# Order of plain, shared and direct steps in the eight steady-state FFN gate/up blocks

A Trainium2 kernel in Tile, reviewed for correctness before it was run.

## The reference

~~~python
import jax, jax.numpy as jnp
from jax import lax
import numpy as np
D_MODEL = 2048
BATCH = 1
SEQ = 256
DEPTH = 1
D_MIX = D_MODEL
D_LRU = D_MIX // 2
D_RET = D_MIX - D_LRU
LRU_BLOCKS = 8
LRU_BLOCK_W = D_LRU // LRU_BLOCKS
CONV_W = 4
LRU_C = 8.0
RET_HEADS = 8
RET_HD = D_RET // RET_HEADS
CHUNK = 128
ROPE_BASE = 10000.0
D_FF = ((8 * D_MODEL + 3 * 256 - 1) // (3 * 256)) * 256
EPS = 1e-6
SPLITS = (D_LRU, 2 * D_LRU, 2 * D_LRU + D_RET, 2 * D_LRU + 2 * D_RET, 2 * D_LRU + 3 * D_RET)
D_IN = 2 * D_LRU + 4 * D_RET
kernel_name = "hymba_rglru_retention_hybrid"
def rmsnorm(x, w):
    xf = x.astype(jnp.float32)
    y = xf * lax.rsqrt(jnp.mean(xf * xf, axis=-1, keepdims=True) + EPS)
    return (y * w.astype(jnp.float32)).astype(x.dtype)
def causal_depthwise_conv(x, w, b):
    S = x.shape[1]
    xp = jnp.pad(x, ((0, 0), (CONV_W - 1, 0), (0, 0)))
    y = b
    for tap in range(CONV_W):
        y = y + xp[:, tap:tap + S, :] * w[tap]
    return y
def rg_lru(u, wa, ba, wx, bx, lam):
    B, S, _ = u.shape
    uf = u.astype(jnp.float32)
    ub = uf.reshape(B, S, LRU_BLOCKS, LRU_BLOCK_W)
    r = jax.nn.sigmoid(jnp.einsum('bsnc,ncd->bsnd', ub, wa.astype(jnp.float32)).reshape(B, S, D_LRU) + ba)
    i = jax.nn.sigmoid(jnp.einsum('bsnc,ncd->bsnd', ub, wx.astype(jnp.float32)).reshape(B, S, D_LRU) + bx)
    log_a = LRU_C * r * jax.nn.log_sigmoid(lam.astype(jnp.float32))
    a = jnp.exp(log_a)
    b = jnp.sqrt(-jnp.expm1(2.0 * log_a)) * (i * uf)
    def combine(left, right):
        a1, b1 = left
        a2, b2 = right
        return a1 * a2, a2 * b1 + b2
    _, h = lax.associative_scan(combine, (a, b), axis=1)
    return h.astype(u.dtype)
def rope(t, cos, sin):
    half = t.shape[-1] // 2
    t1, t2 = t[..., :half], t[..., half:]
    c = cos[None, :, None, :]
    s = sin[None, :, None, :]
    return jnp.concatenate([t1 * c - t2 * s, t1 * s + t2 * c], axis=-1)
def retention(q, k, v, g, gn_w):
    B, S, _ = q.shape
    H, Dh, C = RET_HEADS, RET_HD, CHUNK
    N = S // C
    f32 = jnp.float32
    pos = jnp.arange(S, dtype=f32)
    inv_freq = ROPE_BASE ** (-jnp.arange(0, Dh, 2, dtype=f32) / Dh)
    ang = pos[:, None] * inv_freq[None, :]
    cos, sin = jnp.cos(ang), jnp.sin(ang)
    qh = rope(q.astype(f32).reshape(B, S, H, Dh), cos, sin)
    kh = rope(k.astype(f32).reshape(B, S, H, Dh), cos, sin) * (Dh ** -0.5)
    vh = v.astype(f32).reshape(B, S, H, Dh)
    qc = qh.reshape(B, N, C, H, Dh)
    kc = kh.reshape(B, N, C, H, Dh)
    vc = vh.reshape(B, N, C, H, Dh)
    log_gamma = jnp.log1p(-jnp.exp2(-5.0 - jnp.arange(H, dtype=f32)))
    idx = jnp.arange(C)
    diff = idx[:, None] - idx[None, :]
    causal = diff >= 0
    decay = jnp.where(causal[None], jnp.exp(log_gamma[:, None, None] * jnp.where(causal, diff, 0)[None].astype(f32)), 0.0)
    scores = jnp.einsum('bnqhd,bnkhd->bnhqk', qc, kc) * decay[None, None]
    inner = jnp.einsum('bnhqk,bnkhe->bnqhe', scores, vc)
    zeta = jnp.exp(log_gamma[None, :] * (C - 1 - idx).astype(f32)[:, None])
    kv = jnp.einsum('bnkhd,bnkhe->bnhde', kc * zeta[:, :, None], vc)
    chunk_decay = jnp.exp(log_gamma * C)[:, None, None]
    def step(R, kv_n):
        return R * chunk_decay + kv_n, R
    _, R_prev = lax.scan(step, jnp.zeros((B, H, Dh, Dh), f32), jnp.moveaxis(kv, 1, 0))
    R_prev = jnp.moveaxis(R_prev, 0, 1)
    xi = jnp.exp(log_gamma[None, :] * (idx + 1).astype(f32)[:, None])
    cross = jnp.einsum('bnqhd,bnhde->bnqhe', qc * xi[:, :, None], R_prev)
    o = (inner + cross).reshape(B, S, H, Dh)
    mu = jnp.mean(o, axis=-1, keepdims=True)
    var = jnp.mean(jnp.square(o - mu), axis=-1, keepdims=True)
    on = ((o - mu) * lax.rsqrt(var + EPS)).reshape(B, S, D_RET) * gn_w.astype(f32)
    return (jax.nn.silu(g.astype(f32)) * on).astype(q.dtype)
def setup_inputs(seed: int = 0) -> dict:
    key = jax.random.key(seed)
    ks = jax.random.split(key, 20)
    f32 = jnp.float32
    def nrm(k, shape, scale):
        return jax.random.normal(k, shape, f32) * scale
    u = jax.random.uniform(ks[8], (DEPTH, D_LRU), f32, 0.9, 0.999)
    s = u ** (1.0 / LRU_C)
    lru_lambda = jnp.log(s) - jnp.log1p(-s)
    return {
        "x": nrm(ks[0], (BATCH, SEQ, D_MODEL), 1.0),
        "ln1_w": 1.0 + nrm(ks[1], (DEPTH, D_MODEL), 0.02),
        "w_in": nrm(ks[2], (DEPTH, D_MODEL, D_IN), D_MODEL ** -0.5),
        "conv_w": nrm(ks[3], (DEPTH, CONV_W, D_LRU), CONV_W ** -0.5),
        "conv_b": nrm(ks[4], (DEPTH, D_LRU), 0.01),
        "gate_a_w": nrm(ks[5], (DEPTH, LRU_BLOCKS, LRU_BLOCK_W, LRU_BLOCK_W), LRU_BLOCK_W ** -0.5),
        "gate_a_b": nrm(ks[6], (DEPTH, D_LRU), 0.01),
        "gate_x_w": nrm(ks[7], (DEPTH, LRU_BLOCKS, LRU_BLOCK_W, LRU_BLOCK_W), LRU_BLOCK_W ** -0.5),
        "gate_x_b": nrm(ks[9], (DEPTH, D_LRU), 0.01),
        "lru_lambda": lru_lambda,
        "ret_gn_w": 1.0 + nrm(ks[10], (DEPTH, D_RET), 0.02),
        "w_out": nrm(ks[11], (DEPTH, D_MIX, D_MODEL), D_MIX ** -0.5),
        "ln2_w": 1.0 + nrm(ks[12], (DEPTH, D_MODEL), 0.02),
        "w_ffn_gate": nrm(ks[13], (DEPTH, D_MODEL, D_FF), D_MODEL ** -0.5),
        "w_ffn_up": nrm(ks[14], (DEPTH, D_MODEL, D_FF), D_MODEL ** -0.5),
        "w_ffn_down": nrm(ks[15], (DEPTH, D_FF, D_MODEL), D_FF ** -0.5),
        "final_norm_w": 1.0 + nrm(ks[16], (D_MODEL,), 0.02),
    }
def reference(x, ln1_w, w_in, conv_w, conv_b, gate_a_w, gate_a_b, gate_x_w, gate_x_b,
              lru_lambda, ret_gn_w, w_out, ln2_w, w_ffn_gate, w_ffn_up, w_ffn_down, final_norm_w):
    h = x
    for l in range(DEPTH):
        u = rmsnorm(h, ln1_w[l])
        proj = jnp.einsum('bsd,de->bse', u, w_in[l])
        lru_x, lru_g, q, k, v, ret_g = jnp.split(proj, SPLITS, axis=-1)
        lru_x = causal_depthwise_conv(lru_x, conv_w[l], conv_b[l])
        y_lru = rg_lru(lru_x, gate_a_w[l], gate_a_b[l], gate_x_w[l], gate_x_b[l], lru_lambda[l])
        y_lru = y_lru * jax.nn.gelu(lru_g)
        y_ret = retention(q, k, v, ret_g, ret_gn_w[l])
        y = jnp.concatenate([y_lru, y_ret], axis=-1)
        h = h + jnp.einsum('bse,ed->bsd', y, w_out[l])
        u = rmsnorm(h, ln2_w[l])
        ff = jax.nn.silu(jnp.einsum('bsd,df->bsf', u, w_ffn_gate[l])) * jnp.einsum('bsd,df->bsf', u, w_ffn_up[l])
        h = h + jnp.einsum('bsf,fd->bsd', ff, w_ffn_down[l])
    return rmsnorm(h, final_norm_w)
_drawn_inputs = setup_inputs
def setup_inputs(seed=0):
    import zlib
    import numpy as np
    out = dict(_drawn_inputs(seed))
    spreads = {}
    factors = {'ln1_w': 2.929,
     'conv_b': 9.048,
     'gate_a_b': 64.0,
     'gate_x_b': 64.0,
     'ret_gn_w': 6.952,
     'ln2_w': 4.275,
     'final_norm_w': 8.456}
    for name, (base, spread) in spreads.items():
        noise = np.random.default_rng([zlib.crc32(name.encode()), seed]).standard_normal(out[name].shape)
        drawn = base * np.exp(spread * noise) if base else spread * noise
        out[name] = __import__('jax').numpy.asarray(drawn.astype(out[name].dtype))
    for name, factor in factors.items():
        out[name] = (out[name] * factor).astype(out[name].dtype)
    return out
~~~

## The kernel before

This version gave wrong values:

~~~text
output 0 (1, 256, 2048): relative error 4.719e-01 (under 2e-2 is asked for); farthest at (0, 101, 1668): 0.6981345415115356 for -20.809659957885742
~~~

Parts that the change does not touch are left out, as marked.

~~~python
import math
from contextlib import ExitStack
import concourse.bass as bass
import concourse.tile as tile
from concourse import mybir
from concourse._compat import with_exitstack
F32 = mybir.dt.float32
F32R = mybir.dt.float32r
AF = mybir.ActivationFunctionType
ALU = mybir.AluOpType
PSUM = bass.MemoryType.PSUM
P = 128
D = 2048
S = 256
KT = D // P
DFF = 5632
FT = DFF // P
NLRU = 8
NH = 8
EPS = 1e-6
TINY = 1e-30
C_LN1, C_LN2, C_CW, C_CB, C_BA, C_BX, C_LAM, C_GN = 0, 16, 32, 64, 72, 80, 88, 96
N_SMALL = 104
SUMMED = ((), (4, 5), (2, 3)) + ((1, 2, 3),) + ((0, 1, 2, 3),) * 9
SUMMED_OUT, SUMMED_FFN = (4, 5), (0, 1, 2, 3)
PLAIN = ((4, 5, 6, 7, 0, 1, 2, 3),) * 2 + (tuple(range(8)),) * 11
STEPS = ("pppspppspp", "ppspdpsdpp", "pdpsdpspspp") + ("pspsdpsdpsdp",) + ("pspsdpsdpsdd",) * 8 + ("psdpsdpsddp",)
EARLY_DOWN = (0, 1, 2)
SUMMED_DOWN = (10, 13, 16, 19), (5, 7, 9, 11, 13, 15, 17)
ORDER_DOWN = (3, 4, 0, 5, 6, 1, 7, 8, 2) + tuple(range(9, 22)), tuple(range(22))
@with_exitstack
def tile_hymba_layer(ctx: ExitStack, tc: tile.TileContext, A: dict, out: bass.AP):
    nc = tc.nc
    v, act, pool, pe = nc.vector, nc.scalar, nc.gpsimd, nc.tensor
    cpool = ctx.enter_context(tc.tile_pool(name="consts", bufs=1))
    apool = ctx.enter_context(tc.tile_pool(name="acts", bufs=60))
    xpool = ctx.enter_context(tc.tile_pool(name="resid", bufs=8))
    rpool = ctx.enter_context(tc.tile_pool(name="raw", bufs=6))
    wpool = ctx.enter_context(tc.tile_pool(name="split", bufs=4))
    early = ctx.enter_context(ExitStack())
    epool = early.enter_context(tc.tile_pool(name="conv", bufs=2))
    tpool = early.enter_context(tc.tile_pool(name="tmp", bufs=6))
    late = []
    pmm = ctx.enter_context(tc.tile_pool(name="pmm", bufs=4, space=PSUM))
    paux = ctx.enter_context(tc.tile_pool(name="paux", bufs=4, space=PSUM))
    counter = [0]
    def nm(s):
        counter[0] += 1
        return f"{s}_{counter[0]}"
    def act_tile(name, dt=F32):
        return apool.tile([P, 512], dt, tag="act", name=nm(name))
    def res_tile(name, dt=F32):
        return xpool.tile([P, 512], dt, tag="xh", name=nm(name))
    def late_tile(name, dt=F32):
        return late[0].tile([P, 512], dt, tag="late", name=nm(name))
    def tmp(name):
        return tpool.tile([P, S], F32, tag="tmp", name=nm(name))
    def bank(name):
        return pmm.tile([P, 512], F32, tag="mm", name=nm(name))
    def aux(name):
        return paux.tile([P, 512], F32, tag="aux", name=nm(name))
    xt = []
    for i in range(KT // 2):
        xt.append(xpool.tile([P, 512], F32, tag="xh", name=f"x_{i}"))
    small = cpool.tile([P, N_SMALL], F32, name="small")
    def xs(k):
        return xt[k // 2][:, (k % 2) * S : (k % 2) * S + S]
    ident = cpool.tile([P, P], F32, name="ident")
    ones = cpool.tile([P, P], F32, name="ones")
    eps_t = cpool.tile([P, 1], F32, name="eps_t")
    v.memset(ones, 1.0)
    v.memset(eps_t, EPS)
    warm = cpool.tile([P, 1], F32, name="warm")
    act.activation(out=warm, in_=eps_t, func=AF.Tanh)
    ps_warm = aux("warm")
    for _ in range(9):
        pe.matmul(ps_warm[:, :P], ones, ones, start=True, stop=True)
    def col(c):
        return small[:, c : c + 1]
    def split(dst_h, dst_l, src):
        act.copy(out=dst_h, in_=src)
        v.tensor_tensor(out=dst_l, in0=src, in1=dst_h.bitcast(F32), op=ALU.subtract)
    class Unit:
        n_loads = 2
        def __init__(self, src, pieces=1, before=None, after=None):
            self.src, self.pieces, self.before, self.after = src, pieces, before, after
            self.h, self.l = [], []
        def load(self, j):
            raw = rpool.tile([P, 1024], F32, tag="raw", name=nm("raw"))
            h = wpool.tile([P, 1024], F32R, tag="wh", name=nm("wh"))
            l = wpool.tile([P, 1024], F32R, tag="wl", name=nm("wl"))
            n = 1024 // self.pieces
            for p in range(self.pieces):
                o = p * n
                nc.sync.dma_start(out=raw[:, o : o + n], in_=self.src[:, j * 1024 + o : j * 1024 + o + n])
                if self.before:
                    self.before(j * self.pieces + p)
            for p in range(self.pieces):
                o = p * n
                split(h[:, o : o + n], l[:, o : o + n], raw[:, o : o + n])
                if self.after:
                    self.after(j * self.pieces + p)
            self.h.append(h)
            self.l.append(l)
        def part(self, k, w, c0, cw):
            o = k * w + c0
            j, o = o // 1024, o % 1024
            return self.h[j][:, o : o + cw], self.l[j][:, o : o + cw]
    halfway = []
    program = []
    def mm_fm1(ps, wh, wl, hl, first, last):
        pe.matmul(ps, wh, hl[:, :S], start=first, stop=False)
        pe.matmul(ps, wh, hl[:, S:], start=False, stop=False)
        pe.matmul(ps, wl, hl[:, :S], start=False, stop=last)
    def mm_tm(ps, hl, t, wh, wl, first, last):
        if isinstance(hl, tuple):
            h, l, o = hl
            ah, al = h[:, o + t * P : o + t * P + P], l[:, o + t * P : o + t * P + P]
        else:
            ah, al = hl[:, t * P : t * P + P], hl[:, S + t * P : S + t * P + P]
        pe.matmul(ps, ah, wh, start=first, stop=False)
        pe.matmul(ps, ah, wl, start=False, stop=False)
        pe.matmul(ps, al, wh, start=False, stop=last)
    def halves(ps, dst):
        act.copy(out=dst, in_=ps[:, S : 2 * S])
        v.tensor_tensor(out=dst, in0=ps[:, :S], in1=dst, op=ALU.add)
    def fm_tile(unit, acts, order, post, room=bank):
        def run():
            ps = room("fm")
            for n in range(0, len(order), 2):
                if n == 8 and halfway:
                    halfway.pop()()
                two = [(*unit.part(k, P, 0, P), acts[k]) for k in order[n : n + 2]]
                for i, (wh, _, hl) in enumerate(two):
                    pe.matmul(ps, wh, hl, start=n + i == 0, stop=False)
                for i, (_, wl, hl) in enumerate(two):
                    pe.matmul(ps[:, :S], wl, hl[:, :S], start=False, stop=n + i == len(order) - 1)
            post(ps)
        program.append(([unit], run))
    def tm_block(units, acts, post, together=1, split=()):
        pieces = [(0, 0, 512)] + [(1, c0, cw) for c0, cw in split or [(0, 512)]]
        ps = {}
        def mm(unit, i, k, piece):
            t, c0, cw = piece
            wh, wl = unit.part(k, 512, c0, cw)
            first, last = i == 0 and k == 0, i == len(units) - 1 and k == 3
            mm_tm(ps[piece][:, c0 : c0 + cw], acts(4 * i + k), t, wh, wl, first, last)
        def chunk(first, group):
            def run():
                if first == 0:
                    for piece in pieces:
                        ps[piece] = bank("tm")
                its = [(unit, first + n, k) for n, unit in enumerate(group) for k in range(4)]
                if first + len(group) < len(units):
                    for it in its:
                        for piece in pieces:
                            mm(*it, piece)
                    return
                for piece in pieces:
                    for it in its:
                        mm(*it, piece)
                    t, c0, cw = piece
                    post(t, ps[piece], c0, cw)
            return run
        n = len(units) - together
        for i in range(n):
            program.append(([units[i]], chunk(i, [units[i]])))
        program.append((units[n:], chunk(n, units[n:])))
    later = []
    def defer(steps, f):
        later.append([steps, f])
    def tick():
        due = []
        for e in later:
            e[0] -= 1
        due = [e for e in later if e[0] <= 0]
        for e in due:
            later.remove(e)
        for e in due:
            e[1]()
    def rsqrt_small(dst, var, scale, n):
        t0 = cpool.tile([P, n], F32, name=nm("rs0"))
        t1 = cpool.tile([P, n], F32, name=nm("rs1"))
        act.activation(out=t1, in_=var, func=AF.Sqrt, scale=scale, bias=eps_t)
        v.tensor_scalar(out=t0, in0=var, scalar1=scale, scalar2=EPS, op0=ALU.mult, op1=ALU.add)
        v.reciprocal(out=t1, in_=t1)
        v.tensor_tensor(out=t0, in0=t0, in1=t1, op=ALU.mult)
        v.tensor_tensor(out=t0, in0=t0, in1=t1, op=ALU.mult)
        v.tensor_scalar(out=t0, in0=t0, scalar1=-0.5, scalar2=1.5, op0=ALU.mult, op1=ALU.add)
        v.tensor_tensor(out=dst, in0=t0, in1=t1, op=ALU.mult)
    def rms_scale(sumsq, r_tok, r_bc, then=None):
        ps = aux("rms")
        for t in range(2):
            pe.matmul(ps[:, 2 * t : 2 * t + 2], sumsq[:, t * P : t * P + P], ones[:, 0:2], start=True, stop=True)
        rsqrt_small(r_tok, ps[:, 0:4:2], 1.0 / D, 2)
        dg = tmp("diag")
        for t in range(2):
            v.tensor_scalar(
                out=dg[:, t * P : t * P + P], in0=ident, scalar1=r_tok[:, t : t + 1], scalar2=None, op0=ALU.mult
            )
        def spread():
            ps2 = aux("rmsb")
            pe.matmul(ps2[:, :S], ones, dg, start=True, stop=True)
            act.copy(out=r_bc, in_=ps2[:, :S])
            if then:
                then()
        halfway.append(spread)
    r1_tok = cpool.tile([P, 2], F32, name="r1_tok")
    r1 = cpool.tile([P, S], F32, name="r1")
    r2_tok = cpool.tile([P, 2], F32, name="r2_tok")
    sumsq = cpool.tile([P, 512], F32, name="sumsq")
    u = [None] * KT
    def make_u(k):
        hl = act_tile("u", F32R)
        act.activation(out=hl[:, :S], in_=xs(k), func=AF.Copy, scale=col(C_LN1 + k))
        v.scalar_tensor_tensor(
            out=hl[:, S:], in0=xs(k), scalar=col(C_LN1 + k), in1=hl[:, :S].bitcast(F32),
            op0=ALU.mult, op1=ALU.subtract,
        )
        u[k] = hl
    def squares():
        for i in range(KT // 2):
            sq = act_tile("sq") if i else sumsq
            act.activation(out=sq, in_=xt[i], func=AF.Square)
            if i:
                pool.tensor_tensor(out=sumsq, in0=sumsq, in1=sq, op=ALU.add)
        pool.tensor_tensor(out=sumsq[:, :S], in0=sumsq[:, :S], in1=sumsq[:, S:], op=ALU.add)
    gw = [None] * 4
    c2 = cpool.tile([P, NLRU], F32, name="c2")
# ... lines 230 to 244 left out
    def lru_decay():
        lam = small[:, C_LAM : C_LAM + NLRU]
        n8 = [P, NLRU]
        al, e, q, s, p = (cpool.tile(n8, F32, name=nm("lam")) for _ in range(5))
# ... lines 249 to 266 left out
    def lru_in(n, ps):
        xe = epool.tile([P, 260], F32, tag="xe", name=nm("xe"))
# ... lines 269 to 334 left out
    cr = cpool.tile([P, S], F32, name="cr")
    sr = cpool.tile([P, S], F32, name="sr")
# ... lines 337 to 375 left out
    def head(h):
# ... lines 377 to 383 left out
        def pv():
# ... lines 385 to 390 left out
            for t in range(2):
# ... lines 392 to 394 left out
                st = epool.tile([P, 6], F32, tag="st", name=nm("st"))
# ... lines 396 to 398 left out
    mv = cpool.tile([P, 16, 2], F32, name="mv")
    gr = cpool.tile([P, 16], F32, name="gr")
    gnh = cpool.tile([P, NH], F32, name="gnh")
    gm = cpool.tile([P, 16], F32, name="gm")
# ... lines 403 to 444 left out
    sq2 = cpool.tile([P, 2, 4], F32, name="sq2")
    v2 = cpool.tile([P, 2], F32, name="v2")
# ... lines 447 to 469 left out
    NB = DFF // 512
    ff = [None] * (FT // 2)
    class Quad:
# ... lines 473 to 477 left out
        def cut(self, names, raw):
# ... lines 479 to 483 left out
            h, l = (wpool.tile([P, 1024], F32R, tag=g, name=nm(g)) for g in ("wh", "wl"))
# ... lines 485 to 487 left out
        def load(self, half):
            r = rpool.tile([P, 1024], F32, tag="raw", name=nm("raw"))
# ... lines 490 to 508 left out
    EIGHT = (
# ... lines 510 to 512 left out
    LAST = tuple(e for c in ("c11", "c21", "c12", "c22") for e in EIGHT if e[0] == c)
    SEVEN = (
# ... lines 515 to 517 left out
    DIRECT = ("c11", "a12", "b21"), ("c21", "a22", "t4"), ("c12", "s4", "b22")
# ... lines 519 to 563 left out
    class Shared(Quad):
        hl = None, None
        def load(self, half):
            r = rpool.tile([P, 1024], F32, tag="raw", name=nm("raw"))
# ... lines 568 to 571 left out
            if half == 0:
                self.ra = r
                h, l = self.hl = [wpool.tile([P, 1024], F32R, tag=g, name=nm(g)) for g in ("wh", "wl")]
# ... lines 575 to 583 left out
    class Direct(Quad):
# ... lines 585 to 588 left out
        def load(self, half):
            r = rpool.tile([P, 1024], F32, tag="raw", name=nm("raw"))
# ... lines 591 to 678 left out
    ssq = cpool.tile([P, 2, 5], F32, name="ssq")
    pre = cpool.tile([P, 2], F32, name="pre")
    m3 = cpool.tile([P, 2], F32, name="m3")
    r3 = cpool.tile([P, 2], F32, name="r3")
    rw3 = cpool.tile([P, 2], F32, name="rw3")
# ... lines 684 to 846 left out
    def swap():
        early.close()
        late.append(ctx.enter_context(tc.tile_pool(name="late", bufs=4)))
    blocks = [Block(d, lambda i, d=d: A["w_out"][8 * d + i], y, out_post(d), STEPS[d], SUMMED[d]) for d in range(2)]
    blocks += [
        Block(2 + j, lambda i, j=j: A["w_gu"][8 * j + i], hh, ffn_post(j), STEPS[2 + j], SUMMED[2 + j])
        for j in range(NB)
    ]
# ... lines 855 to 863 left out
    AHEAD = 3
# ... lines 865 to 901 left out
def kernel(**inputs):
# ... lines 903 to 947 left out
    for name, a in arrays.items():
        a = np.ascontiguousarray(a)
        feed[f"in_{name}"] = a
        aps[name] = nc.dram_tensor(f"in_{name}", a.shape, mybir.dt.from_np(a.dtype), kind="ExternalInput").ap()
    out = nc.dram_tensor("out", (S, D), F32, kind="ExternalOutput").ap()
# ... lines 953 to 957 left out
~~~

## The change

The layer computes its output projection and its FFN gate/up products in blocks of eight weight quads. Some quads go through a seven-product scheme, whose shared products are formed one block ahead and whose direct products are added in the block itself. `STEPS` gives the order in which each block issues plain (`p`), shared (`s`) and direct (`d`) steps. The change makes the eight steady-state blocks a regular `psd` rotation, so that no two direct steps follow each other and the load on the weight splitting and the tensor engine is even.

~~~diff
--- before.py
+++ after.py
@@ -23,9 +23,9 @@
 N_SMALL = 104
 SUMMED = ((), (4, 5), (2, 3)) + ((1, 2, 3),) + ((0, 1, 2, 3),) * 9
 SUMMED_OUT, SUMMED_FFN = (4, 5), (0, 1, 2, 3)
 PLAIN = ((4, 5, 6, 7, 0, 1, 2, 3),) * 2 + (tuple(range(8)),) * 11
-STEPS = ("pppspppspp", "ppspdpsdpp", "pdpsdpspspp") + ("pspsdpsdpsdp",) + ("pspsdpsdpsdd",) * 8 + ("psdpsdpsddp",)
+STEPS = ("pppspppspp", "ppspdpsdpp", "pdpsdpspspp") + ("pspsdpsdpsdp",) + ("psdpsdpsdpsd",) * 8 + ("psdpsdpsddp",)
 EARLY_DOWN = (0, 1, 2)
 SUMMED_DOWN = (10, 13, 16, 19), (5, 7, 9, 11, 13, 15, 17)
 ORDER_DOWN = (3, 4, 0, 5, 6, 1, 7, 8, 2) + tuple(range(9, 22)), tuple(range(22))
 @with_exitstack
~~~

## The check

The check is the build for the chip, then a run in the instruction-level simulator with its race detector on. The run must end, and the outputs must be finite and agree with the reference within bounds. The ways it can end:

A. it passes
B. a data race: two accesses to the same memory (SBUF, PSUM or DRAM) that nothing orders, a PSUM bank conflict among them
C. a semaphore race: a wait that different increments can meet, or an increment or clear that is not ordered with a wait and can change what the wait sees
D. deadlock or hang: instructions wait on each other for ever, whether the build finds the cycle, the simulator stops, or the run times out
E. NaN or inf turns up in an output or on the way
F. wrong values: finite, but they differ from the reference by more than the check allows
G. a read of memory that was never written or still holds another tile's data, or an access out of bounds
H. the build refuses the kernel: no space, an operand or instruction that the hardware rules do not allow, or a check of the builder such as low-precision accumulation
I. the chip stops the program with an error

## The review, before the run

Only one string changes, `"pspsdpsdpsdd"` to `"psdpsdpsdpsd"`, for blocks 4 to 11. The bodies of `Block`, `Shared.load`, `Direct.load` and the posts are not shown. Some points below are therefore inferred from the tables.

**Counts (safe).**
- Both strings have 4 `p`, 4 `s` and 4 `d`.
- `d` matches `len(SUMMED[b])` in every block: 0, 2, 2, 3, then 4.
- `p` matches 8 minus that: 8, 6, 6, 5, then 4.
- `s` matches the next block's summed units: 2, 2, 3, 4, then 4. The last block's 3 match `EARLY_DOWN`.
- No unit is dropped or doubled by the string itself, and blocks still have 12 steps. Block-level spacing for `defer`/`tick` is unchanged.

**Weight buffers (likely safe).** `raw` has 6 slots, and `wh` and `wl` have 4 each. `Shared` takes its pair at half 0 and holds `self.ra` until half 1. The neighbours in the new string are `ps`, `sd` and `dp`. All of them already occur in `"psdpsdpsddp"`, so no new pattern of held slots appears. Tile orders slot reuse.

**PSUM (4 `mm` plus 4 `aux` banks).** The first `p` stays at index 0 and the first `s` at index 1. The first claim on banks after the previous block's evacuation is therefore the same. A new slot cycle is unlikely. Tile serialises same-bank accesses of two engines within a tile and makes every semaphore here, so a data or semaphore race is unlikely.

**Shared sums before the next block.** The last `s` moves from index 9 to 10, leaving one step behind it instead of two. Every other block leaves at least two. If the combination follows the last `s` directly, its data dependencies keep it correct. If it is queued with `defer(steps, f)`, the shorter tail could move it past the next block's first `p`. This makes the change riskier, not safer.

**What ends a block.** `LAST` regroups the eight plain products by bank, so a final plain step can finish `c11`, `c21`, `c12` and `c22` in turn. Blocks 0, 1, 2, 3 and 12 all end in `p`; block 12 even ends `ddp`. Only the eight edited blocks end in `d`, both before and after. `DIRECT` touches `c11`, `c21` and `c12`, never `c22`. If evacuation hangs on the last plain step, the direct products after it miss the result: two per block before, one now.

**Does this repair the known error?** The starting version has relative error 0.47, with a worst miss of about 21. That size suggests error spread over the whole output rather than a few bad columns. It is far too large for rounding in the hi/lo split.

As a rough estimate, one missing direct step disturbs `c12` and `c21` by about 4/16 of their energy, because `s4` and `t4` are four-term sums. Two missing steps in 8 of 11 FFN blocks give a final relative error near 0.5. One missing step still gives roughly 0.35, far over 2e-2.

If the cause lies elsewhere, such as in signs, activation sums, the down projection or the posts, reordering equal counts does not touch it. Accumulation order only changes rounding.

The old local patterns also survive elsewhere. Block 3 keeps the prefix `pspsd`, block 12 keeps an interior `dd`, and the edited blocks still end in `d`. For the edit to cure the error, the fault must be specific to two direct steps closing a block. No visible line shows that.

**Other outcomes.** Shapes, dtypes and allocations are unchanged, and the earlier version built and ran to finite values. A build refusal, NaN or unwritten read is therefore improbable.

**Least trusted place:** the end of blocks 4 to 11, where a direct step closes the accumulation and only one step follows the last shared step.

Chances: A 37%, B 1%, C 1%, D 5%, E 1%, F 52%, G 2%, H 1%, I 0%.

Forecast: F.

## The result

The version gave wrong values.

~~~text
output 0 (1, 256, 2048): relative error 3.420e-01 (under 2e-2 is asked for); farthest at (0, 0, 1449): -13.540690422058105 for 1.5353825092315674
~~~

## The repair

A later version passed the same check. Against the failing version:

~~~diff
--- before.py
+++ after.py
@@ -15,24 +15,24 @@
 KT = D // P
 DFF = 5632
 FT = DFF // P
 NLRU = 8
 NH = 8
 EPS = 1e-6
 TINY = 1e-30
 C_LN1, C_LN2, C_CW, C_CB, C_BA, C_BX, C_LAM, C_GN = 0, 16, 32, 64, 72, 80, 88, 96
 N_SMALL = 104
-SUMMED = ((), (4, 5), (2, 3)) + ((1, 2, 3),) + ((0, 1, 2, 3),) * 9
+SUMMED = ((), (4, 5), (2, 3)) + ((1, 2, 3), (0, 1, 2, 3)) * 4 + ((1, 2, 3), (1, 2, 3))
 SUMMED_OUT, SUMMED_FFN = (4, 5), (0, 1, 2, 3)
 PLAIN = ((4, 5, 6, 7, 0, 1, 2, 3),) * 2 + (tuple(range(8)),) * 11
-STEPS = ("pppspppspp", "ppspdpsdpp", "pdpsdpspspp") + ("pspsdpsdpsdp",) + ("psdpsdpsdpsd",) * 8 + ("psdpsdpsddp",)
+STEPS = ("pppspppspp", "ppspdpsdpp", "pdpsdpspspp") + ("pspsdpsdpsdp", "psdpsdpsddp") * 4 + ("psdpsdpsdpp", "psdpsdpsdpp")
 EARLY_DOWN = (0, 1, 2)
-SUMMED_DOWN = (10, 13, 16, 19), (5, 7, 9, 11, 13, 15, 17)
+SUMMED_DOWN = (9, 12, 14, 16, 18), (5, 7, 9, 11, 13, 15, 17)
 ORDER_DOWN = (3, 4, 0, 5, 6, 1, 7, 8, 2) + tuple(range(9, 22)), tuple(range(22))
 @with_exitstack
 def tile_hymba_layer(ctx: ExitStack, tc: tile.TileContext, A: dict, out: bass.AP):
     nc = tc.nc
     v, act, pool, pe = nc.vector, nc.scalar, nc.gpsimd, nc.tensor
     cpool = ctx.enter_context(tc.tile_pool(name="consts", bufs=1))
     apool = ctx.enter_context(tc.tile_pool(name="acts", bufs=60))
     xpool = ctx.enter_context(tc.tile_pool(name="resid", bufs=8))
     rpool = ctx.enter_context(tc.tile_pool(name="raw", bufs=6))
~~~

## Why

The fault is most likely the last character of the string given to blocks 4 to 11. `"psdpsdpsdpsd"` closes each of those eight blocks with a direct step after the block's final plain step. `Block` is not printed, so the mechanism below is inferred from the tables and the three results.

**What the tables show.** `DIRECT` lists `("c11", "a12", "b21"), ("c21", "a22", "t4"), ("c12", "s4", "b22")`. This matches the three products of a seven-product scheme that each feed a single output. `EIGHT` serves the plain steps, and `LAST` regroups it by output: `c11`, `c21`, `c12`, `c22`. That grouping suits a final plain step that completes each output bank in turn, after which the bank is evacuated. A direct step issued later would add its three products to a result already copied out. The values stay finite, but those products are missing.

**Counts are not the fault.** `p`, `s` and `d` number 4, 4 and 4 in both the old and the new string. They agree with `SUMMED` and with the next block's needs.

**Why the figures fit.**
- The earlier string `"pspsdpsdpsdd"` leaves two direct steps after the last `p`; the new one leaves one. `SUMMED` is the same in both versions.
- The error fell from 0.4719 to 0.3420, a ratio of 1.38. Its square is 1.90, close to the 2 expected when half as many independent contributions are missing.
- One lost direct step removes about 1/16 of the energy of `c11`, and about 4/16 each of `c21` and `c12`, because `t4` and `s4` are taken to be four-term sums. With 8 of the 11 FFN blocks affected, an error of some tenths follows.

**What the repair does.** Every entry of its `STEPS` ends in `p`. Blocks 3 to 10 alternate `"pspsdpsdpsdp"` and `"psdpsdpsddp"`, and blocks 11 and 12 use `"psdpsdpsdpp"`. Each direct step therefore precedes a plain step of its own block. The version passes, so this is a cure; on this reading it is one because the products now reach the output.

The repair also clears other suspects:
- Adjacent direct steps are harmless, since `"psdpsdpsddp"` keeps `dd`.
- Four summed units in a block are harmless in themselves, since four blocks keep `(0, 1, 2, 3)`.
- A last `s` with two steps behind it is harmless, since `"pspsdpsdpsdp"` has its last `s` where `"pspsdpsdpsdd"` had it. Those two strings differ only in the final character.

**The other edits.** The new `SUMMED` keeps the counts matched: a block ending `ddp` has three `s`, so the block after it has three summed units. That change accompanies the new strings. `SUMMED_DOWN` concerns the down projection, and no printed line ties it to this fault. The summed units in the FFN blocks drop from 41 to 36 while its first tuple grows from four to five, which looks like rebalancing.

A smaller repair to try would keep `SUMMED` and use a string with the same counts that ends in `p`, such as `"pspsdpsdsddp"` (not run). Whether its `sds` run suits the raw and split buffers is not settled.

**Not settled.** The printed lines do not show whether the late products fall into a bank already read or are skipped some other way. The repair also ends the run of consecutive blocks with four summed units, and no run separates that from the final `p`. Nor does it keep a last `s` with one step behind it, so that tail, new in the failing version, is not cleared either. A limit on such runs would not readily explain why reordering alone lowered the error.

## On a chip

On this explanation the same products would be missing on a chip, because the fault lies in the order of the instructions and not in a rule of the checker. The Trainium skill's PSUM page says of a related mistake, one accumulation group's first matmul clearing another group's bits, that it gives wrong numbers and no error; here too the run ended without an error and the comparison with the reference showed the fault. That the direct products come after evacuation is inferred from the tables and the error figures.

## The review in hindsight

The forecast F was right, and the section "What ends a block" decided it. It set the eight edited strings beside the other five, saw that only they end in `d`, and connected this with `LAST` and `DIRECT`. It then counted "two per block before, one now". From that it estimated errors near 0.5 and roughly 0.35; the measured values were 0.472 and 0.342.

One weakness is the 37% for A. The worry that the last `s` "moves from index 9 to 10" was a fair risk to name, and it stands with equal weight in "Least trusted place". Yet the earlier version had its last `s` at index 9 with two steps behind it, exactly as in block 3's `"pspsdpsdpsdp"`, and was already wrong. The one-step tail is new in this version and could therefore not account for the known error, while the closing `d` could. Neither point offers a cure, which would have justified less than 37% for A: the edit leaves the suspected condition in place in all eight blocks.

## What to carry to other kernels

When a schedule is written as a string of step kinds, check the order at its ends as well as the counts: find which kind closes the accumulation and whether any contributing step comes after it. Compare the edited entries with every other entry in the table for a property that only they break. When a change is meant to cure wrong values, estimate the error each version should give; a fall from 0.47 to 0.34, near a factor of the square root of two, fits half of the missing contributions still being missing, and is not a cure.
